# Two-layer modulated transformer backbone: Strassen feed-forward, gMLP and attention sublayers

A Trainium2 kernel in Tile, and a series of changes to it. Each change is traced through the code, then its result is given.

The kernel runs a two-layer backbone whose sublayers are feed-forward, gMLP and attention blocks, each closed by a gated residual and a normalisation. Operands are split into a high and a low part: ScalarE copies the high part, VectorE subtracts it to get the low part, and TensorE sums three products of the parts in PSUM. `split_later` queues the low subtraction in `self.lows`, and `flush` emits it. Weights, reloaded activations and modulation matrices come through small slot pools in SBUF, while modulation vectors are computed in steps that `fill` mixes into the main work. `Pinned` engines keep program order, and tracked dependencies on tiles order the rest.

## The inputs

The reference program's inputs, by name, type and shape:

~~~text
x: float32 [1, 512, 1024]
c: float32 [1, 1024]
ctx: float32 [1, 256, 1024]
c_ctx: float32 [1024]
w_mod: float32 [2, 1024, 9216]
b_mod: float32 [2, 9216]
ln_g: float32 [2, 3, 1024]
ln_b: float32 [2, 3, 1024]
ffn_w_in: float32 [2, 2, 1024, 5632]
ffn_w_out: float32 [2, 2, 2816, 1024]
gmlp_w_in: float32 [1, 1024, 6144]
gmlp_ln_g: float32 [1, 3072]
gmlp_ln_b: float32 [1, 3072]
gmlp_w_s: float32 [1, 8, 128, 128]
gmlp_b_s: float32 [1, 8, 128]
gmlp_w_out: float32 [1, 3072, 1024]
attn_w_qkv: float32 [1, 1024, 1536]
attn_q_norm: float32 [1, 128]
attn_k_norm: float32 [1, 128]
attn_w_o: float32 [1, 1024, 1024]
~~~

## The kernel

This version passes the check below. Parts that the changes do not touch are left out, as marked.

~~~python
from contextlib import ExitStack, contextmanager, nullcontext
import concourse.bass as bass
import concourse.tile as tile
from concourse import bass_isa, mybir
from concourse.masks import make_identity
F32 = mybir.dt.float32
F32R = mybir.dt.float32r
AF = mybir.ActivationFunctionType
ALU = mybir.AluOpType
AX = mybir.AxisListType
P = 128
D = 1024
KD = D // P
LAT = 512
CTX = 256
NB_LAT = LAT // P
NB_CTX = CTX // P
NB = NB_LAT + NB_CTX
TOK = LAT + CTX
DEPTH = 2
N_MOD = 9
D_FF = 2816
GMLP_HALF = 3072
GMLP_CH = GMLP_HALF // P
GMLP_GROUPS = 8
HEAD_DIM = 128
N_HEADS = 8
N_KV = 2
GRID_W = 64
ALPHA = (2.0 * DEPTH) ** 0.25
LN_EPS = 1e-5
Z_EPS = LN_EPS / ALPHA**2
RMS_EPS = 1e-6
FF = D_FF // P
W_BUFS = 8
RAW_BUFS = 6
MRAW_BUFS = 3
ZRAW_BUFS = 3
READ_LATER, TURN_LATER = 4, 7
FIRST_OPEN = [(2, 0), (3, 0), (4, 0)]
SECOND_OPEN = [(2, 1), (0, 0), (3, 1), (1, 0), (4, 1), (0, 1), (5, 0), (1, 1), (5, 1)]
OPEN = [(0, 0), (1, 0), (0, 1), (2, 0), (1, 1), (3, 0), (2, 1), (4, 0), (3, 1), (5, 0), (4, 1), (5, 1)]
OPENED = 6
KEPT, READ_BACK = 4, 10
KEPT_LAT, READ_BACK_LAT = 12, 9
AHEAD = 3
CLOSE, CLOSE_LAT = 6, 8
HALF = 3
HT = HALF * P
MOD_PLAN = [
# ... lines 51 to 58 left out
    def __init__(self, tc, engine):
        self.tc, self.engine = tc, engine
    def __getattr__(self, name):
        f = getattr(self.engine, name)
        def call(*args, **kwargs):
            return self.tc.keep_in_program_order(f(*args, **kwargs))
        return call
class Backbone:
    def __init__(self, tc, io):
        self.tc, self.nc, self.io = tc, tc.nc, io
        nc = tc.nc
        self.pe, self.dve, self.act = Pinned(tc, nc.tensor), nc.vector, nc.scalar
        self.sp, self.pool = Pinned(tc, nc.sync), Pinned(tc, nc.gpsimd)
    def run(self):
        tc = self.tc
        with (
            tc.tile_pool(name="const", bufs=1) as self.const,
            tc.tile_pool(name="main", bufs=1) as self.main,
            tc.tile_pool(name="small", bufs=2) as self.small,
            tc.tile_pool(name="dram", bufs=1, space=bass.MemoryType.DRAM) as self.dram,
# ... lines 79 to 82 left out
    def psum_layout(self, pairs):
        self.psum_stack.close()
        pool = self.tc.tile_pool(name=f"psum{pairs}", bufs=8 - 2 * pairs, space=bass.MemoryType.PSUM)
        self.psum, self.pairs = self.psum_stack.enter_context(pool), pairs
    def bank(self):
        return self.psum.tile([P, 512], F32, tag="ps", name="ps")
    def pair(self):
        return self.psum.tile([P, 1024], F32, tag="pp", bufs=self.pairs, name="pp")
    def box(self, name, dt=F32R):
        return self.main.tile([P, 3072], dt, tag="box", bufs=9, name=name)
    def q(self, *shape):
        return self.main.tile([P, *shape], F32, tag="q", bufs=6, name="q")
    def sm(self, shape, name, bufs=4, dt=F32):
        if shape == [P]:
            name, bufs = "s512", 3
        return self.small.tile([P, *shape], dt, tag=name, name=name, bufs=bufs)
    def mm(self, out, lhsT, rhs, start, stop, **kw):
        self.pe.matmul(out, lhsT, rhs, start=start, stop=stop, **kw)
    def tp(self, out, in_):
        n = in_.shape[0]
        self.pe.transpose(out, in_, self.ident[0:n, 0:n])
    def split(self, hi, lo, src):
        i = self.act.copy(hi, src)
        self.dve.tensor_tensor(lo, src, hi.bitcast(F32), ALU.subtract)
        return i.ins
    def split_later(self, hi, lo, src, key=None):
        self.act.copy(hi, src)
        self.lows.append((key, lambda: self.dve.tensor_tensor(lo, src, hi.bitcast(F32), ALU.subtract)))
    def flush(self):
        lows, self.lows = self.lows, []
        for _, f in lows:
            f()
    def slot(self, post, n=1, fills=0):
        self.flush()
        self.pump(n)
        if self.combining is not None:
            post()
            if next(self.combining, self) is self:
                self.combining = None
        else:
            self.fill(fills)
            post()
    def rstd(self, var, n, mul=None, eps=LN_EPS):
        ve = self.sm([n], f"ve{n}")
        rs = self.sm([n], f"rs{n}", 8 if n == 4 else 4)
        if mul is None:
            self.dve.tensor_scalar(ve, var, eps, None, ALU.add)
        else:
            self.dve.tensor_scalar(ve, var, mul, eps, ALU.mult, ALU.add)
        self.last_rstd = self.nc.gpsimd.tensor_tensor(rs, ve, self.mhalf[:, 0:1].to_broadcast([P, n]), ALU.pow).ins
        return rs
    def weight_order(self):
        io = self.io
        jobs = []
        def ffn(l, s, strassen=True, kernel_start=False):
            wi = io["ffn_w_in"][l, s].rearrange("(k p) f -> p k f", p=P)
            wo = io["ffn_w_out"][l, s]
            def cut(o, f, half):
                return wi[:, 4 * half : 4 * half + 4, o + f * P : o + f * P + P]
# ... lines 142 to 144 left out
            for f in range(FF):
                if strassen:
                    srcs = [cut(0, f, 0), cut(D_FF, f, 0), cut(D_FF, f, 1), cut(0, f, 1)]
                    jobs.append(("r" if f < OPENED else "s", srcs))
                else:
                    jobs.append(("u", [cut(o, f, half) for o in (0, D_FF) for half in range(2)]))
            if strassen:
                through(wo, FF)
            else:
                order = Acts.orders(FF, KEPT_LAT, READ_BACK_LAT)[0]
                out(wo, order[:-CLOSE_LAT], 1)
                out(wo, order[-CLOSE_LAT:], CLOSE_LAT)
        def piece(wo, f, half):
            return wo[f * P : f * P + P, half * 512 : half * 512 + 512]
        def out(wo, order, n):
            for x in range(0, len(order), n):
                jobs.append(("u", [piece(wo, f, half) for half in range(2) for f in order[x : x + n]]))
        def through(wo, n):
            for half, order in enumerate(Acts.orders(n, KEPT, READ_BACK)):
                jobs.append(("u", [piece(wo, f, half) for f in order]))
        wm = io["w_mod"][0].rearrange("(k p) f -> p k f", p=P)
# ... lines 166 to 192 left out
    def load_raw(self):
        while self.raw_live < RAW_BUFS and self.wsrc:
            src = self.wsrc.pop(0)
            raw = self.main.tile([P, 512], F32, tag="raw", bufs=RAW_BUFS, name="raw")
# ... lines 197 to 200 left out
    def take(self):
        self.load_raw()
        return self.wraw.pop(0)
    def drop(self, n):
        self.raw_live -= n
        self.load_raw()
    def sums(self):
        return self.main.tile([P, 512], F32, tag="sums", bufs=2, name="sums")
    def unit_of(self, src):
        w = self.main.tile([P, 2, 512], F32R, tag="w", bufs=W_BUFS, name="w")
        self.split_later(w[:, 0], w[:, 1], src, w)
        if not self.slots:
            self.flush()
        return w
# ... lines 215 to 246 left out
    def pump(self, most=9):
        while self.wlive + self.reserve < W_BUFS and most:
            w = next(self.unit, None)
            if w is None:
                return
            self.wready.append(w)
            self.wlive += 1
            most -= 1
    def weights(self, n):
        while len(self.wready) < n:
            assert self.wlive + self.reserve < W_BUFS
            self.pump(1)
        out, self.wready = self.wready[:n], self.wready[n:]
        if any(key is w for key, _ in self.lows for w in out):
            self.flush()
        return out
    def release(self, n):
        self.wlive -= n
    def filler_raw(self):
        while len(self.mraw) < MRAW_BUFS and self.mseq:
            raw = self.main.tile([P, 512], F32, tag="mraw", bufs=MRAW_BUFS, name="mraw")
            self.sp.dma_start(raw, self.mseq.pop(0))
            self.mraw.append(raw)
    def next_raw(self):
        self.filler_raw()
        return self.mraw.pop(0)
    def zplace(self):
        return self.main.tile([P, 512], F32, tag="zraw", bufs=ZRAW_BUFS, name="zraw")
    def acc(self):
        return self.main.tile([P, 512], F32, tag="acc", bufs=4, name="acc")
    def mod_unit(self, l, i):
        nc, io = self.nc, self.io
        nconds = self.nconds(l, i)
        m = self.mods[l, i] = self.dram.tile([2, D], F32, name=f"mod{l}{i}")
        for c in range(nconds):
            self.pool.dma_start(m[c : c + 1, :], io["b_mod"][l, i * D : i * D + D].unsqueeze(0))
        for half in range(2):
            accs = [self.acc() for _ in range(nconds)]
            for k in range(KD):
                raw, dve = self.next_raw(), self.dve
                for c in range(nconds):
                    cs = self.cs[:, c * KD + k : c * KD + k + 1]
                    if k:
                        dve.scalar_tensor_tensor(accs[c], raw, cs, accs[c], ALU.mult, ALU.add)
                    else:
                        dve.tensor_scalar(accs[c], raw, cs, None, ALU.mult)
                self.filler_raw()
                if k < KD - 1:
                    yield
            s = slice(half * 512, half * 512 + 512)
            for c in range(nconds):
                nc.gpsimd.partition_all_reduce(accs[c], accs[c], P, bass_isa.ReduceOp.add)
                nc.gpsimd.dma_start(m[c : c + 1, s], accs[c][0:1, :], accum_op=ALU.add)
            yield
        self.mod_sent.add((l, i))
        if i % 3 == 2:
            self.mod_done.add((l, i))
        elif {(l, i - i % 3), (l, i - i % 3 + 1)} <= self.mod_sent:
            self.later(READ_LATER, lambda: self.mod_columns(l, i - i % 3))
    def nconds(self, l, i):
        return 2 if (l, i) < (1, 5) else 1
    def mod_columns(self, l, i):
        n = self.nconds(l, i)
        srcs = [self.mods[l, x][c : c + 1, :] for c in range(n) for x in (i, i + 1)]
        view = self.modT[l][:, 0:n, i * KD : (i + 2) * KD]
        f = self.columns(view, [s.rearrange("o d -> (o d)") for s in srcs])
        assert TURN_LATER > READ_LATER
        def finish():
            f()
            self.mod_done.update({(l, i), (l, i + 1)})
        self.later(TURN_LATER - READ_LATER, finish)
    def later(self, n, f):
        self.pending.append([n, f])
    def residual(self, prev, nblocks):
        for b in range(nblocks):
            self.sp.dma_start(self.z[b], self.zsrc[b])
        if prev is None:
            return
        for half in range(2):
            s = slice(half * 512, half * 512 + 512)
            rows = []
            for name in ("ln_g", "ln_b"):
                row = self.zplace()
                src = self.io[name][prev[0], prev[1], s].unsqueeze(0)
                self.sp.dma_start(row, src.to_broadcast([P, 512]))
                rows.append(row)
            for _ in range(1 if half else 3):
                yield
            for b in range(nblocks):
                z = self.z[b][:, s]
                self.dve.tensor_tensor(z, z, rows[0], ALU.mult)
                self.dve.tensor_tensor(z, z, rows[1], ALU.add)
                yield
    def residual_begin(self, prev, nblocks):
        self.zsum = [self.dram.tile([P, D], F32, name=f"zsum{b}") for b in range(nblocks)]
        self.z_begun = {(b, half) for b in range(nblocks) for half in range(2)}
        bias = self.io["ln_b"][prev[0], prev[1]].unsqueeze(0).to_broadcast([P, D])
        for b in range(nblocks):
            self.pool.dma_start(self.zsum[b], bias)
        self.zgain = [self.acc(), self.acc()]
        for half, gain in enumerate(self.zgain):
            src = self.io["ln_g"][prev[0], prev[1], half * 512 : half * 512 + 512]
            self.sp.dma_start(gain, src.unsqueeze(0).to_broadcast([P, 512]))
        self.zseq = [(b, half) for half in range(2) for b in range(nblocks)]
        self.zraw = []
        self.z_raw()
    def z_raw(self):
        while len(self.zraw) < ZRAW_BUFS - 1 and self.zseq:
            b, half = self.zseq.pop(0)
            raw = self.zplace()
            self.sp.dma_start(raw, self.zsrc[b][:, half * 512 : half * 512 + 512])
            self.zraw.append((b, half, raw))
    def residual_step(self):
# ... lines 360 to 364 left out
    def add_to_z(self, b, half, src):
        s = slice(half * 512, half * 512 + 512)
        op = ALU.add if (b, half) in self.z_begun else ALU.bypass
        self.z_begun.add((b, half))
        self.nc.gpsimd.dma_start(self.zsum[b][:, s], src, accum_op=op)
    def begin_sublayer(self, n):
        mods = [self.mod_unit(*m) for m in MOD_PLAN[n]]
        self.mseq += [
            self.io["w_mod"][l, k * P : k * P + P, i * D + half * 512 : i * D + half * 512 + 512]
# ... lines 374 to 377 left out
        if n == 0:
            mods.insert(0, self.vectors_rest())
        self.filler = (s for u in mods for s in u)
    def fill(self, n=1):
        for _ in range(n):
            with self.behind():
                for x in self.pending:
                    x[0] -= 1
                due = [x for x in self.pending if x[0] < 0]
                self.pending = [x for x in self.pending if x[0] >= 0]
                for _, f in due:
                    f()
                next(self.filler, None)
# ... lines 391 to 396 left out
            yield
    def need(self, *units):
        for u in units:
            while u not in self.mod_done:
                self.fill()
    def load_gate(self, l, i, nblocks):
        self.need((l, i))
        gate = self.main.tile([P, 2, D], F32, tag="gate", bufs=1, name="gate")
        for c in range(2 if nblocks > NB_LAT else 1):
            self.sp.dma_start(gate[:, c], self.mods[l, i][c : c + 1, :].to_broadcast([P, D]))
        self.gate = gate
    def mod_vectors(self, l, i, nconds, prev):
        dve = self.dve
        A = self.sm([2, KD], "modA", 2)
        B = self.sm([2, KD], "modB", 2)
        shift = self.modT[l][:, 0:nconds, i * KD : (i + 1) * KD]
        scale = self.modT[l][:, 0:nconds, (i + 1) * KD : (i + 2) * KD]
        a, b = A[:, 0:nconds], B[:, 0:nconds]
        dve.tensor_scalar(a, scale, 1.0, None, ALU.add)
        r = prev * KD
        bT = self.lnT[:, 1, r : r + KD].unsqueeze(1).to_broadcast([P, nconds, KD])
        gT = self.lnT[:, 0, r : r + KD].unsqueeze(1).to_broadcast([P, nconds, KD])
        dve.tensor_tensor(b, a, bT, ALU.mult)
        dve.tensor_tensor(b, b, shift, ALU.add)
        dve.tensor_tensor(a, a, gT, ALU.mult)
        self.A, self.B = A, B
# ... lines 423 to 434 left out
    def new_comb(self, name):
        self.comb[name] = self.box("comb")[:, :].rearrange("p (x k t) -> p x k t", x=2, k=4)
    def h_part(self, b, half):
        s = slice(b * P, b * P + P)
        if self.kind == "s":
            c = self.comb["B21" if half else "B11"]
            return c[:, 0, :, s], c[:, 1, :, s]
        return self.h[0][half][:, :, s], self.h[1][half][:, :, s]
    def hk(self, x, k):
        return self.h[x][k // 4][:, k % 4]
    def h_transposes(self, b, half):
        ps = self.bank()
        for kk in range(4):
            k = half * 4 + kk
# ... lines 449 to 476 left out
    def make_h(self, b):
        banks = [self.h_transposes(b, half) for half in range(2)]
        for low in self.h_modulate((b, 0, banks[0], False), (b, 1, banks[1], True)):
            self.last_low = low().ins
    def combine(self):
# ... lines 482 to 486 left out
        def low(name, n, src):
            sub(part(name, 1, n), src, part(name, 0, n).bitcast(F32))
            if n == HALF - 1:
                self.made.add(name)
        h1, h2, t1, t4 = [], [], [], []
        for n in range(HALF):
# ... lines 493 to 507 left out
            t4.append(cut(self.main.tile([P, 512], F32, tag="mraw", bufs=MRAW_BUFS, name="t4")))
# ... lines 509 to 547 left out
    def norm_stats(self, st):
        mv = self.sm([2], "mv")
        self.dve.bn_aggr(mv, st)
        return mv, self.rstd(mv[:, 1:2], 1, eps=Z_EPS)
    def norm_bias(self, mv, rs):
        nb = self.sm([1], "nb")
        self.dve.scalar_tensor_tensor(nb, mv[:, 0:1], -1.0, rs, ALU.mult, ALU.mult)
        return nb
    def products(self, ps, b, acts, ws, first=True, last=True):
        n = len(acts)
        for f in range(n):
            ahi, alo = acts[f](b)
            w = ws[f]
            self.mm(ps, ahi, w[:, 0], first and f == 0, False)
            self.mm(ps, ahi, w[:, 1], False, False)
            self.mm(ps, alo, w[:, 0], False, last and f == n - 1)
# ... lines 564 to 570 left out
    def accumulate(self, b, half, acts, ws, factor):
        ps = self.bank()
        self.products(ps, b, acts, ws)
        self.add_to_z(b, half, self.gated(b, half, ps, factor))
    def add_gated(self, b, half, ps, factor, st):
        z = self.z[b][:, half * 512 : half * 512 + 512]
        self.dve.tensor_tensor(z, z, self.gated(b, half, ps, factor), ALU.add)
        self.dve.bn_stats(st[:, half], z)
    def close(self, b, banks, acts, ws, factor, st, first=True):
        n = len(acts)
        for half in range(2):
            self.products(banks[half], b, acts, ws[half * n : half * n + n], first)
        return [lambda half=half: self.add_gated(b, half, banks[half], factor, st) for half in range(2)]
    def stats(self, nblocks):
        st = self.sm([NB, 2, 6], "st", 1)
        return [st[:, b] for b in range(nblocks)]
    def out_proj(self, acts, l, i, factor, end, prev, gate_at=2):
        self.pin(True)
        n = acts.n
        orders = acts.orders(n, KEPT, READ_BACK)
        acts.feed(0, 3)
        self.new_z(NB)
        residual = iter(())
        st = self.stats(NB)
        banks, adds = {}, []
        for half, order in enumerate(orders):
            body = n - CLOSE * half
            for x in range(body):
                f = order[x]
                (w,) = self.weights(1)
                for b in range(NB):
                    if not x:
                        if half:
                            z = self.z[b][:, 0:512]
                            adds.append((b, z, self.gated(b, 0, banks[b], factor)))
                        banks[b] = self.bank()
                    self.products(banks[b], b, [acts.of(f)], [w], x == 0, x == n - 1)
                    if b == 2:
                        self.flush()
                        self.pump(1)
                        acts.prepare(half, x + AHEAD)
                self.release(1)
                self.flush()
                if not half and x == 1:
                    residual = self.residual(prev, NB)
                    next(residual, None)
                if not half and x == gate_at:
                    self.load_gate(l, i + 2, NB)
                if adds and x:
                    b, z, tmp = adds.pop(0)
                    self.dve.tensor_tensor(z, z, tmp, ALU.add)
                    self.dve.bn_stats(st[b][:, 0], z)
                else:
                    next(residual, None)
                if not half or x > 3:
                    acts.feed(half, 3 - half)
                if half or x < n - 2:
                    self.fill(1)
        for _ in residual:
            pass
        rest = [acts.of(f) for f in orders[1][n - CLOSE :]]
        ws = self.weights(CLOSE)
        self.flush()
        self.pump()
        self.pin(False)
        def closing(b):
            self.products(banks[b], b, rest, ws, False)
            if b == NB - 1:
                self.release(CLOSE)
                self.pump()
            return [lambda: self.add_gated(b, 1, banks[b], factor, st[b])], st[b]
        end.run(NB, closing)
    def out_proj_latent(self, acts, l, i, factor, end, prev):
# ... lines 644 to 646 left out
        self.new_z(NB_LAT)
        residual = iter(())
        banks = {}
        for x in range(n - CLOSE_LAT):
            ws = self.weights(2)
            for b in range(NB_LAT):
                for half in range(2):
                    if not x:
                        banks[b, half] = self.bank()
                    self.products(banks[b, half], b, [acts.of(order[x])], ws[half : half + 1], x == 0, False)
                if b % 2:
                    self.flush()
                    self.pump(1)
                    if b == 1:
                        acts.prepare(0, x + AHEAD + 1)
                        next(residual, None)
            self.release(2)
            acts.feed(0, 4)
            if x == 1:
                residual = self.residual(prev, NB_LAT)
                next(residual, None)
                self.load_gate(l, i + 2, NB_LAT)
        for _ in residual:
            pass
        st = self.stats(NB_LAT)
        end.begin(NB_LAT)
        x = n - CLOSE_LAT + AHEAD + 1
        ws = self.weights(CLOSE_LAT)
        rest = order[n - CLOSE_LAT :]
        for b in range(NB_LAT):
            for k in range(0, CLOSE_LAT, 2):
                fs = rest[k : k + 2]
                self.products(banks[b, 0], b, [acts.of(f) for f in fs], ws[k : k + 2], False, k == CLOSE_LAT - 2)
                if not b:
                    acts.feed(0, 4)
                    for _ in range(2):
                        acts.prepare(0, x)
                        x += 1
                self.flush()
                if b == NB_LAT - 1:
                    self.release(2)
                    self.pump(2)
            self.add_gated(b, 0, banks[b, 0], factor, st[b])
        self.flush()
        ws = self.weights(CLOSE_LAT)
        self.flush()
        self.pin(False)
        def closing(b):
            self.products(banks[b, 1], b, [acts.of(f) for f in rest], ws, False)
            return [lambda: self.add_gated(b, 1, banks[b, 1], factor, st[b])], st[b]
        end.last(NB_LAT, closing)
    def hook(self):
        if self.hooks:
            self.hooks.pop(0)()
    def product(self, ps, name, go_on=False):
# ... lines 702 to 705 left out
        for k in range(4):
            s = slice(k * P, k * P + P)
            first, last = not go_on and k == 0, k == 3
            kw = dict(skip_group_check=True) if go_on else {}
# ... lines 710 to 712 left out
    def part_bank(self):
        return self.bank()[:, 0:HT]
    def open_half(self, f, half):
        if not half:
# ... lines 717 to 720 left out
            self.product(b1, "B11")
            return lambda: self.act.copy(v, b1)
        v, g, b1 = self.begun[f]
        self.begun[f] = v, g
        self.product(b1, "B21", True)
        return lambda: self.act.activation(g, b1, AF.Silu)
    def new_pieces(self, f):
        if f in (0, 2):
            if f == 2:
                t = self.main.tile([P, 4, HT], F32, tag="gate", bufs=1, name="pieces")
# ... lines 731 to 743 left out
    def tile_strassen(self, place, opened, fills):
        act, dve = self.act, self.dve
        T1, T2 = slice(0, HT), slice(HT, TOK)
        temp = lambda: self.q(512)[:, 0:HT]
        def step(ps, name, post, go_on=False, fills=0):
            self.product(ps, name, go_on)
            self.slot(post, 2, fills)
            self.release(1)
# ... lines 752 to 770 left out
        def first():
            add(c, v, b4)
            to = g if m is None else m[:, T1]
            dve.tensor_tensor(to, g, c, ALU.mult)
            done(T1, to)
# ... lines 776 to 794 left out
    def pin(self, on):
        self.flush()
        self.slots = on
        self.dve = Pinned(self.tc, self.nc.vector) if on else self.nc.vector
        self.act = Pinned(self.tc, self.nc.scalar) if on else self.nc.scalar
# ... lines 800 to 811 left out
        def part(n, cols):
            for x in range(2):
                self.in_proj(banks[n][x][:, cols], ws[n][2 * x : 2 * x + 2], cols)
# ... lines 815 to 828 left out
        def gate_part(pg):
            s = self.q(512)
            self.act.activation(s, pg, AF.Silu)
            return s
        def up_part(m, done, s, pu):
            to = s if m is None else m
            self.dve.tensor_tensor(to, s, pu, ALU.mult)
            done(cols, to)
# ... lines 837 to 894 left out
    def gmlp(self, l, i, nblocks, end, prev):
        nc, io, dve, act = self.nc, self.io, self.dve, self.act
        CC = GMLP_HALF // 512
        spill = [self.dram.tile([TOK, 512], F32, name=f"v_spill{cc}") for cc in range(CC)]
        vst = [self.const.tile([P, CC, 6], F32, name=f"vst{b}") for b in range(NB)]
# ... lines 900 to 903 left out
        def load_ws(g):
            if g < GMLP_GROUPS:
                wg = ws_raw[g] = self.sm([P], "w_s")
                self.sp.dma_start(wg, io["gmlp_w_s"][0, g])
        def group(g):
# ... lines 909 to 913 left out
            wT = self.main.tile([P, 2, P], F32R, tag="sums", bufs=2, name="w_sT")
# ... lines 915 to 962 left out
        var = self.const.tile([P, NB], F32, name="v_var")
        mean = self.const.tile([P, NB], F32, name="v_mean")
# ... lines 965 to 970 left out
        nb = self.const.tile([P, NB], F32, name="v_nb")
# ... lines 972 to 991 left out
        for j in range(GMLP_CH):
# ... lines 993 to 1004 left out
            mix = spatial(vn, wT)
            if j and j + 1 < GMLP_CH:
                us.append(project())
            banks = us.pop(0)
            fetch(j + 2)
            m, done = acts.place(j)
            base = self.sm([P], "base", 2)
            dve.scalar_tensor_tensor(base, r, self.sguT[:, GMLP_CH + j : GMLP_CH + j + 1], bs, ALU.mult, ALU.add)
            gain = self.sguT[:, j : j + 1]
            S, u = sbox[:, 2 * (j % 2)], sbox[:, 2 * (j % 2) + 1]
            S3 = S.rearrange("p (b t) -> p b t", t=P)
            base3 = base[:, :].unsqueeze(1).to_broadcast([P, 2, P])
            for step in range(2):
                for bb in range(NB // 2):
# ... lines 1019 to 1022 left out
                    )
            if j + 1 < GMLP_CH:
                vns.append(normed(NB if j else 3))
            for x, ps in enumerate(banks):
                cols = slice(x * HT, x * HT + HT)
                act.activation(u[:, cols], ps, AF.Gelu)
                to = (u if m is None else m)[:, cols]
                dve.tensor_tensor(to, u[:, cols], S[:, cols], ALU.mult)
                done(cols, to)
                self.flush()
            with nullcontext() if j else self.tc.issue_after(self.last_split):
                self.pump()
            self.fill(int(0 < j < GMLP_CH - 1))
        self.out_proj(acts, l, i, 1.0, end, prev)
    def rms(self, x, nh):
        sq = self.q(512)[:, 0 : nh * P]
        self.act.activation(sq, x, AF.Square)
        ss = self.sm([nh], f"ss{nh}")
        self.dve.tensor_reduce(ss, sq.rearrange("p (h d) -> p h d", d=P), AX.X, ALU.add)
        return self.rstd(ss, nh, mul=1.0 / HEAD_DIM, eps=RMS_EPS)
    def rope(self, x, b):
        dve = self.dve
        t = self.rope_t[:, b].unsqueeze(1).to_broadcast([P, N_KV, 2, 64])
        w = self.q(2, N_KV, 2, 64)
        x1, x2 = x[:, :, 0:64], x[:, :, 64:128]
        for n, y in enumerate((x1, x2)):
            dve.tensor_tensor(w[:, n], y.unsqueeze(2).to_broadcast([P, N_KV, 2, 64]), t, ALU.mult)
        dve.tensor_tensor(x1, w[:, 0, :, 0], w[:, 1, :, 1], ALU.subtract)
        dve.tensor_tensor(x2, w[:, 0, :, 1], w[:, 1, :, 0], ALU.add)
    def rope_tables(self):
        self.rope_q = []
        for n in range(2):
            t = self.main.tile([P, NB_LAT, 2, 64], F32, tag="sums", bufs=2, name="rope_q")
            g = self.qk_gain[:, 0, n * 64 : n * 64 + 64].unsqueeze(1).to_broadcast([P, NB_LAT, 64])
            for x in range(2):
                self.dve.tensor_tensor(t[:, :, x], self.rope_t[:, :, x], g, ALU.mult)
            self.rope_q.append(t)
    def rope_gain(self, x, b):
        dve = self.dve
        w = [self.q(4, 2, 64) for _ in range(2)]
        x1, x2 = x[:, :, 0:64], x[:, :, 64:128]
        for n, y in enumerate((x1, x2)):
            t = self.rope_q[n][:, b].unsqueeze(1).to_broadcast([P, 4, 2, 64])
            dve.tensor_tensor(w[n], y.unsqueeze(2).to_broadcast([P, 4, 2, 64]), t, ALU.mult)
        dve.tensor_tensor(x1, w[0][:, :, 0], w[1][:, :, 1], ALU.subtract)
        dve.tensor_tensor(x2, w[0][:, :, 1], w[1][:, :, 0], ALU.add)
    def transposed(self, src, dst):
        n = len(src)
        ps = self.bank()
        for x in range(n):
            self.tp(ps[:, x * P : x * P + P], src[x])
        view = ps[:, 0 : n * P].rearrange("p (n t) -> p n t", t=P)
        return lambda: self.split(dst[0], dst[1], view)
    def attention(self, l, i, nblocks, end, prev):
        nc, io, dve, act = self.nc, self.io, self.dve, self.act
# ... lines 1078 to 1081 left out
        def kv_out(b, ps):
            act.copy(ks[:, b], ps[:, 0:256])
            for h in range(N_KV):
                self.split(vv[:, h, 0, b], vv[:, h, 1, b], ps[:, 256 + h * P : 256 + h * P + P])
# ... lines 1086 to 1100 left out
        def q_proj(half, **kw):
            self.token_proj(
                range(NB_LAT),
                lambda b, ps: act.copy(q_tok[half][b], ps[:, :].rearrange("p (h d) -> p h d", d=P)),
                1,
                **kw,
            )
        def q_norm(half, b):
            q = q_tok[half][b]
            q_rs[half, b] = self.rms(q.rearrange("p h d -> p (h d)"), 4)
            self.rope_gain(q, b)
        def new_qT(half, p):
            box = self.box("qT")
            qT[half, p] = box[:, 0:2048].rearrange("p (x h t) -> p x h t", x=2, h=4)
            boxes.append(box)
            o_t[len(boxes) - 1] = box[:, 2048:3072].rearrange("p (x t) -> p x t", x=2)
# ... lines 1117 to 1162 left out
        GROUPS = ((0, 4), (4, NB))
# ... lines 1164 to 1172 left out
        def values(pr):
            h, b = units[2 * pr]
            v = vv[:, h // 4]
            po = self.bank()[:, 0 : 2 * P]
            for t0, t1 in ((0, 3), (3, NB)):
                for t in range(t0, t1):
# ... lines 1179 to 1184 left out
            if h >= 4 and h not in o_t:
                o = ((h - 4) % 2) * 1024
                o_t[h] = boxes[(h - 4) // 2][:, o : o + 1024].rearrange("p (x t) -> p x t", x=2)
            c = slice(b * P, b * P + 2 * P)
            self.split(o_t[h][:, 0, c], o_t[h][:, 1, c], po)
            yield
        def outputs(kv):
            return [
                lambda b, o=o_t[4 * kv + h]: (o[:, 0, b * P : b * P + P], o[:, 1, b * P : b * P + P])
                for h in range(4)
            ]
        def first_scores():
            for b in range(2):
                q_transposed(0, b)
            for n in range(AHEAD):
                state[n] = softmax(*scores(n))
        AHEAD, PAIRS = 3, 2
        state, o_t, qT, boxes, q_rs = {}, {}, {}, [], {}
        q_proj(0)
        new_qT(0, 0)
        self.psum_layout(PAIRS)
        q1 = self.main.tile([P, NB_LAT, 4, P], F32, tag="gate", bufs=1, name="q_tok")
        q_tok.append([q1[:, b] for b in range(NB_LAT)])
        for x in range(N_KV):
            k_transposed(x)
        for b in range(2):
            q_norm(0, b)
        q_proj(1, between=first_scores)
        for b in range(2, NB_LAT):
            q_norm(0, b)
        new_qT(0, 1)
        for b in (2, 3):
# ... lines 1217 to 1222 left out
        def step():
            if queue and next(queue[0], self) is self:
                queue.pop(0)
                step()
        for n in range(len(units)):
            if n < 12 and n % 3 == 1:
                q_norm(1, n // 3)
            if n + AHEAD < len(units):
                sc = scores(n + AHEAD)
                todo = probs(n, state.pop(n))
                for f in todo:
                    f()
                state[n + AHEAD] = softmax(*sc)
            else:
                for f in probs(n, state.pop(n)):
# ... lines 1238 to 1260 left out
        for b in range(nblocks):
            self.sp.dma_start(self.z[b], self.zsum[b])
        st = self.stats(nblocks)
        def closing(b):
            if b == 1:
                while queue:
                    step()
            banks = [self.bank(), self.bank()]
            return self.close(b, banks, outputs(1), wo, 1.0, st[b]), st[b]
        end.run(NB_LAT, closing)
        self.release(8)
    def setup(self):
        nc, io, const = self.nc, self.io, self.const
        self.ident = const.tile([P, P], F32, name="ident")
        make_identity(nc, self.ident)
        one = const.tile([P, 1], F32, name="one")
        nc.gpsimd.memset(one, 1.0)
        self.mhalf = const.tile([P, 1], F32, name="mhalf")
        nc.gpsimd.memset(self.mhalf, -0.5)
        self.cs = const.tile([P, 2 * KD], F32, name="cs")
        self.modT = [const.tile([P, 2, N_MOD * KD], F32, name=f"modT{l}") for l in range(DEPTH)]
        self.lnT = const.tile([P, 2, DEPTH * 3 * KD], F32, name="lnT")
        self.sguT = const.tile([P, 2 * GMLP_CH], F32, name="sguT")
        self.qk_gain = const.tile([P, 2, P], F32, name="qk_gain")
        self.ones = const.tile([P, P], F32R, name="ones")
        self.bT = const.tile([P, 2 * KD], F32, name="bT")
        steps = [
            self.columns(self.cs, [io["c"][0], io["c_ctx"]], AF.Silu),
            self.columns(self.bT, [io["b_mod"][0, 0 : 2 * D]]),
        ]
        self.dve.tensor_copy(self.ones, one[:, :].to_broadcast([P, P]))
        for f in steps:
            f()
        self.csr = const.tile([P, KD, 4], F32R, name="csr")
        cs = self.cs[:, :].rearrange("p (c k) -> p k c", k=KD)
        self.last_split = self.split(self.csr[:, :, 0:2], self.csr[:, :, 2:4], cs)
    def columns(self, dst, srcs, func=None):
        rows = self.sm([P], "rows", 2)
        n = 0
        for s in srcs:
            s = s.rearrange("(k p) -> k p", p=P)
            self.sp.dma_start(rows[n : n + s.shape[0], :], s)
            n += s.shape[0]
        def finish():
            ps = self.bank()
            self.tp(ps[:, 0:n], rows[0:n, :])
            if func is None:
                src = ps[:, 0:n]
                if len(dst.shape) == 3:
                    src = src.rearrange("p (a b) -> p a b", a=dst.shape[1])
                self.dve.tensor_copy(dst, src)
            else:
                self.act.activation(dst, ps[:, 0:n], func)
        return finish
    def vectors_rest(self):
        io = self.io
        def read(*args):
            self.later(READ_LATER, self.columns(*args))
        for t, name in enumerate(("ln_g", "ln_b")):
            read(self.lnT[:, t], [io[name].rearrange("l j d -> (l j d)")])
        for t, name in enumerate(("attn_q_norm", "attn_k_norm")):
            self.sp.dma_start(self.qk_gain[:, t], io[name].to_broadcast([P, P]))
        def rest():
            read(self.sguT, [io["gmlp_ln_g"][0], io["gmlp_ln_b"][0]])
            self.dve.tensor_scalar(self.qk_gain[:, 0], self.qk_gain[:, 0], HEAD_DIM ** -0.5, None, ALU.mult)
        self.later(READ_LATER + 1, rest)
        yield
    def start(self):
        io, act, dve = self.io, self.act, self.dve
        Q = D // 4
        self.new_h("s")
        A = self.A = self.sm([2, KD], "modA", 2)
        B = self.B = self.modT[0][:, :, 0:KD]
        self.new_z(NB)
        for q in range(4):
            for b in range(HALF):
                c = slice(q * Q, q * Q + Q)
                self.nc.gpsimd.dma_start(self.z[b][:, c], io["x"][0, b * P : b * P + P, c])
        def gemv(q):
# ... lines 1340 to 1373 left out
            def finish():
                for x, ps in enumerate(banks):
                    k = 2 * q + x
                    h32 = self.h32[:, k // 4, k % 4]
                    sc, bi = A[:, 0, k : k + 1], B[:, 0, k : k + 1]
                    if x == 0:
                        act.activation(h32, ps[:, 0:HT], AF.Identity, bias=bi, scale=sc)
                    else:
                        dve.tensor_scalar(h32, ps[:, 0:HT], sc, bi, ALU.mult, ALU.add)
                    c = self.comb["B11" if k < 4 else "B21"]
                    self.split(c[:, 0, k % 4], c[:, 1, k % 4], h32)
# ... lines 1385 to 1434 left out
class Acts:
    def __init__(self, k, n, ntok, keep, back, name):
        self.k, self.n, self.ntok, self.back = k, n, ntok, back
        self.per, self.keep, self.free = 3072 // (2 * ntok), keep, n - keep
        self.dram = [k.dram.tile([P, ntok], F32, name=f"{name}{f}") for f in range(self.free)]
# ... lines 1440 to 1443 left out
    def orders(n, keep, back):
        kept, free = list(range(n - keep, n)), list(range(n - keep))
        return kept + free, free[-back:] + free[:-back] + kept
    def parts(self):
        box = self.k.box("acts")
        return box[:, :].rearrange("p (n x t) -> p n x t", n=self.per, x=2)
# ... lines 1450 to 1456 left out
            def done(cols, src):
                if cols.stop == self.ntok:
                    k.pool.dma_start(self.dram[f], to)
# ... lines 1460 to 1465 left out
    def feed(self, half, most):
        wanted = self.wanted[half]
        while len(self.raw) < most and wanted:
            f = wanted.pop(0)
            parts = []
            for o in range(0, self.ntok, self.width):
                raw = self.k.q(512)[:, 0 : self.width]
                cols = slice(o, o + self.width)
                self.k.sp.dma_start(raw, self.dram[f][:, cols])
                parts.append((cols, raw))
            self.raw[f] = parts
    def prepare(self, half, x):
        if x >= self.n:
            return
        f = self.order[half][x]
        if f in self.raw:
            if f % self.per == 0 or not self.fresh:
                self.box, self.fresh = self.parts(), self.per
            m = self.at[f] = self.box[:, self.per - self.fresh]
            self.fresh -= 1
            for cols, raw in self.raw.pop(f):
                self.k.split_later(m[:, 0, cols], m[:, 1, cols], raw)
    def of(self, f):
        m = self.at[f]
        return lambda b: (m[:, 0, b * P : b * P + P], m[:, 1, b * P : b * P + P])
class End:
    def __init__(self, k, n, l, j, nxt):
        self.k, self.n, self.l, self.j, self.nxt = k, n, l, j, nxt
    def begin(self, nblocks):
        k = self.k
        for _ in k.filler:
            pass
        if self.nxt is None:
            rows = k.box("rows", F32)
            self.g, self.b = rows[:, 0:D], rows[:, D : 2 * D]
            for t, name in ((self.g, "ln_g"), (self.b, "ln_b")):
                k.sp.dma_start(t, k.io[name][self.l, self.j].unsqueeze(0).to_broadcast([P, D]))
            return
        f, l, i, blocks, kind = self.nxt
        k.need((l, i), (l, i + 1))
        k.mod_vectors(l, i, 1 if kind == "l" else 2, self.l * 3 + self.j)
        k.new_h("s" if kind == "s" else "c", LAT if kind == "l" else TOK)
        k.zhat = [k.dram.tile([P, D], F32, name=f"zhat{self.n}_{b}") for b in range(blocks)]
        self.early = HALF if kind == "s" else NB_LAT
    def run(self, nblocks, close):
        self.begin(nblocks)
        (self.last if self.nxt is None else self.inner)(nblocks, close)
        self.k.zsrc = self.k.zhat
# ... lines 1514 to 1577 left out
def backbone(tc, io):
    Backbone(tc, io).run()
_INS = [
# ... lines 1581 to 1592 left out
def kernel(**inputs):
# ... lines 1594 to 1598 left out
    for name in _INS + ["rope"]:
        a = rope_table() if name == "rope" else np.ascontiguousarray(inputs[name])
        arrays[f"in_{name}_dram"] = a
        io[name] = nc.dram_tensor(
            f"in_{name}_dram", a.shape, mybir.dt.from_np(a.dtype), kind="ExternalInput"
        ).ap()
    io["out"] = nc.dram_tensor("out_0_dram", (1, LAT, D), F32, kind="ExternalOutput").ap()
# ... lines 1606 to 1610 left out
~~~

## The check

Each version is built for the chip and then run in the instruction-level simulator with its race detector on. The run must end, and the outputs must be finite and agree with the reference within bounds. A version can fail by a data race (a PSUM bank conflict among them), a semaphore race, a deadlock, NaN or inf, wrong values, a read of memory that it has not written, or a refusal by the build. The simulator fills memory that was never written with NaN and refuses most reads of bytes that still belong to an earlier tile. Tile gives a tile its slot at its first write; tiles of one tag take their slots in the order in which the code first writes them, while other ready work may be reordered; a deadlock over slots is found when the kernel is built.

## Change 1, to the kernel above

~~~diff
--- before.py
+++ after.py
@@ -330,7 +330,7 @@
                 src = self.io[name][prev[0], prev[1], s].unsqueeze(0)
                 self.sp.dma_start(row, src.to_broadcast([P, 512]))
                 rows.append(row)
-            for _ in range(1 if half else 3):
+            for _ in range(2 if half else 4):
                 yield
             for b in range(nblocks):
                 z = self.z[b][:, s]
@@ -626,8 +626,6 @@
                     acts.feed(half, 3 - half)
                 if half or x < n - 2:
                     self.fill(1)
-        for _ in residual:
-            pass
         rest = [acts.of(f) for f in orders[1][n - CLOSE :]]
         ws = self.weights(CLOSE)
         self.flush()
@@ -658,7 +656,7 @@
                     self.flush()
                     self.pump(1)
                     if b == 1:
-                        acts.prepare(0, x + AHEAD + 1)
+                        acts.prepare(0, x + AHEAD)
                         next(residual, None)
             self.release(2)
             acts.feed(0, 4)
@@ -666,23 +664,21 @@
                 residual = self.residual(prev, NB_LAT)
                 next(residual, None)
                 self.load_gate(l, i + 2, NB_LAT)
-        for _ in residual:
-            pass
         st = self.stats(NB_LAT)
         end.begin(NB_LAT)
-        x = n - CLOSE_LAT + AHEAD + 1
+        x = n - CLOSE_LAT + AHEAD
         ws = self.weights(CLOSE_LAT)
         rest = order[n - CLOSE_LAT :]
         for b in range(NB_LAT):
             for k in range(0, CLOSE_LAT, 2):
                 fs = rest[k : k + 2]
                 self.products(banks[b, 0], b, [acts.of(f) for f in fs], ws[k : k + 2], False, k == CLOSE_LAT - 2)
+                self.flush()
                 if not b:
                     acts.feed(0, 4)
                     for _ in range(2):
                         acts.prepare(0, x)
                         x += 1
-                self.flush()
                 if b == NB_LAT - 1:
                     self.release(2)
                     self.pump(2)
~~~

The change lengthens the waits in `residual`, drops the loops that drain it in both projections, and in `out_proj_latent` prepares acts one step later and flushes before preparing. Two things are to be checked: whether `out_proj_latent` calls `next(residual, None)` often enough to finish every half of `z` before `add_gated`, and whether `flush` writes each low part `prepare` queues before `products` reads it.

In `out_proj_latent`, `n` is `FF` = 22, so the first loop makes 22 − 8 = 14 trips. `residual` is created and advanced once at the end of trip 1, then once in each of trips 2 to 13: 13 calls. The generator now yields 4 + 4 + 2 + 4 = 14 times, and a block's work stands before its yield. The step for `z[3][:, 512:1024]` never runs, so that half reaches `add_gated` without `ln_g` and `ln_b`. This touches only values, which are compared after the run has ended.

`prepare` queues each low part in `self.lows`; only `flush` emits it. Trip 13 prepares position 16, and its flush at `b` = 3 covers it. In the closing loop at `b` = 0, `k` = 0 multiplies positions 14 and 15, flushes, then prepares 17 and 18 and leaves both low parts queued.

At `k` = 2, `products` reads positions 16 and 17 before the next `self.flush()`. Position 17's `m[:, 1]`, in the `acts` box, has no write yet. Its bytes still belong to the slot's earlier tile, and the read is refused.

Verdict: it reads memory that it has not written, or goes out of bounds.

Result: the version read memory that it had not written, or went out of bounds.

~~~text
RuntimeError: Attempt to read data for sbuf tensor acts_26099 (id: 3341) accessed memory that's potentially conflicting with
  - pT_22076 (line 92, 
~~~

## Change 2, to the kernel above

~~~diff
--- before.py
+++ after.py
@@ -1,7 +1,7 @@
 from contextlib import ExitStack, contextmanager, nullcontext
 import concourse.bass as bass
 import concourse.tile as tile
-from concourse import bass_isa, mybir
+from concourse import mybir
 from concourse.masks import make_identity
 F32 = mybir.dt.float32
 F32R = mybir.dt.float32r
@@ -37,6 +37,7 @@
 MRAW_BUFS = 3
 ZRAW_BUFS = 3
 READ_LATER, TURN_LATER = 4, 7
+PARTIAL = 16
 FIRST_OPEN = [(2, 0), (3, 0), (4, 0)]
 SECOND_OPEN = [(2, 1), (0, 0), (3, 1), (1, 0), (4, 1), (0, 1), (5, 0), (1, 1), (5, 1)]
 OPEN = [(0, 0), (1, 0), (0, 1), (2, 0), (1, 1), (3, 0), (2, 1), (4, 0), (3, 1), (5, 0), (4, 1), (5, 1)]
@@ -275,11 +276,8 @@
     def acc(self):
         return self.main.tile([P, 512], F32, tag="acc", bufs=4, name="acc")
     def mod_unit(self, l, i):
-        nc, io = self.nc, self.io
         nconds = self.nconds(l, i)
-        m = self.mods[l, i] = self.dram.tile([2, D], F32, name=f"mod{l}{i}")
-        for c in range(nconds):
-            self.pool.dma_start(m[c : c + 1, :], io["b_mod"][l, i * D : i * D + D].unsqueeze(0))
+        m = self.mods[l, i] = self.dram.tile([nconds, P, D], F32, name=f"mod{l}{i}")
         for half in range(2):
             accs = [self.acc() for _ in range(nconds)]
             for k in range(KD):
@@ -293,26 +291,43 @@
                 self.filler_raw()
                 if k < KD - 1:
                     yield
-            s = slice(half * 512, half * 512 + 512)
             for c in range(nconds):
-                nc.gpsimd.partition_all_reduce(accs[c], accs[c], P, bass_isa.ReduceOp.add)
-                nc.gpsimd.dma_start(m[c : c + 1, s], accs[c][0:1, :], accum_op=ALU.add)
+                self.pool.dma_start(m[c, :, half * 512 : half * 512 + 512], accs[c])
             yield
-        self.mod_sent.add((l, i))
-        if i % 3 == 2:
-            self.mod_done.add((l, i))
-        elif {(l, i - i % 3), (l, i - i % 3 + 1)} <= self.mod_sent:
-            self.later(READ_LATER, lambda: self.mod_columns(l, i - i % 3))
+        bias = self.io["b_mod"][l, i * D : i * D + D].unsqueeze(0).unsqueeze(0)
+        def fold(n):
+            if n == P:
+                self.pool.dma_start(m[:, 0:1], bias.to_broadcast([nconds, 1, D]), accum_op=ALU.add, max_dma_last_dim=4096)
+            else:
+                self.pool.dma_start(m[:, 0:n], m[:, n : 2 * n], accum_op=ALU.add, max_dma_last_dim=4096)
+            if n > (1 if i % 3 == 2 else PARTIAL):
+                self.later(0, lambda: fold(n // 2))
+                return
+            self.mod_sent.add((l, i))
+            if i % 3 == 2:
+                self.mod_done.add((l, i))
+            elif {(l, i - i % 3), (l, i - i % 3 + 1)} <= self.mod_sent:
+                self.later(0, lambda: self.mod_columns(l, i - i % 3))
+        self.later(0, lambda: fold(P))
     def nconds(self, l, i):
         return 2 if (l, i) < (1, 5) else 1
     def mod_columns(self, l, i):
         n = self.nconds(l, i)
-        srcs = [self.mods[l, x][c : c + 1, :] for c in range(n) for x in (i, i + 1)]
-        view = self.modT[l][:, 0:n, i * KD : (i + 2) * KD]
-        f = self.columns(view, [s.rearrange("o d -> (o d)") for s in srcs])
-        assert TURN_LATER > READ_LATER
+        rows = []
+        for c in range(n):
+            for x in (i, i + 1):
+                row = self.sm([P], "rows", 4)
+                src = self.mods[l, x][c, 0:PARTIAL].rearrange("r (k p) -> (r k) p", p=P)
+                self.sp.dma_start(row, src)
+                rows.append(row)
         def finish():
-            f()
+            ps = self.bank()
+            for x, row in enumerate(rows):
+                self.tp(ps[:, x * P : x * P + P], row)
+            for c in range(n):
+                src = ps[:, 2 * c * P : 2 * (c + 1) * P].rearrange("p (x r k) -> p x k r", x=2, r=PARTIAL)
+                dst = self.modT[l][:, c, i * KD : (i + 2) * KD].rearrange("p (x k) -> p x k", x=2)
+                self.dve.tensor_reduce(dst, src, AX.X, ALU.add)
             self.mod_done.update({(l, i), (l, i + 1)})
         self.later(TURN_LATER - READ_LATER, finish)
     def later(self, n, f):
@@ -403,7 +418,7 @@
         self.need((l, i))
         gate = self.main.tile([P, 2, D], F32, tag="gate", bufs=1, name="gate")
         for c in range(2 if nblocks > NB_LAT else 1):
-            self.sp.dma_start(gate[:, c], self.mods[l, i][c : c + 1, :].to_broadcast([P, D]))
+            self.sp.dma_start(gate[:, c], self.mods[l, i][c, 0:1].to_broadcast([P, D]))
         self.gate = gate
     def mod_vectors(self, l, i, nconds, prev):
         dve = self.dve
@@ -1295,7 +1310,7 @@
         cs = self.cs[:, :].rearrange("p (c k) -> p k c", k=KD)
         self.last_split = self.split(self.csr[:, :, 0:2], self.csr[:, :, 2:4], cs)
     def columns(self, dst, srcs, func=None):
-        rows = self.sm([P], "rows", 2)
+        rows = self.sm([P], "rows", 4)
         n = 0
         for s in srcs:
             s = s.rearrange("(k p) -> k p", p=P)
~~~

The change replaces `partition_all_reduce` with accumulating DMA folds in DRAM, and has `mod_columns` transpose and sum the `PARTIAL` remaining rows. Two things are to be checked: whether the `s512` slots that `sm` gives `[P]` tiles suffice for all the rows `mod_columns` holds until `finish`, and whether each `fold` of `m` lands before the next fold, `mod_columns` or `load_gate` reads its rows.

For `shape == [P]`, `sm` sets `name, bufs = "s512", 3`, whatever count is passed. `nconds` is 2 for every `(l, i)` below `(1, 5)`, so `mod_columns` makes 2 × 2 = 4 rows. Each is read only by `self.tp(ps[:, x * P : x * P + P], row)` in `finish`, which `later` with 3 runs four fills on.

Rows 0 to 2 take the three slots. The fourth `self.sp.dma_start(row, src)` needs row 0's slot, which is free only after row 0's transpose. `self.sp` is `Pinned`, so the loads traced later, `filler_raw` and `Acts.feed` among them, stay behind that DMA. `self.pe` is `Pinned` too, so the transpose stays behind the products traced in between. The products wait for loads, the loads for the fourth row, the fourth row for the transpose, and the transpose for the products. The circle is closed when the kernel is built.

The folds are accumulating DMAs over overlapping rows of one tile `m`. The tracked dependencies put a completion wait between them, as the Trainium skill's DMA page asks, and the readers come after the last fold.

Verdict: it deadlocks.

Result: the version deadlocked.

~~~text
DeadlockException: Deadlock detected!
Tile s512_7135 (needed by I-7136, InstDMACopy from kernel.py::65) is waiting for a slot of tag 's512' (without tag= or offset=, a tile's tag is its name) of pool 'small' (bufs=3); all of that tag's slots are held by s512_7129, s512_7131, s512_7133.
If the tiles on a line above must be live at the same time, raise bufs= for their tag or give some of them another tag.
  line 1621, in kernel: with tile.TileContext(nc) as tc:
~~~

## Change 3, to the kernel above

~~~diff
--- before.py
+++ after.py
@@ -330,7 +330,7 @@
                 src = self.io[name][prev[0], prev[1], s].unsqueeze(0)
                 self.sp.dma_start(row, src.to_broadcast([P, 512]))
                 rows.append(row)
-            for _ in range(1 if half else 3):
+            for _ in range(2 if half else 4):
                 yield
             for b in range(nblocks):
                 z = self.z[b][:, s]
@@ -626,8 +626,6 @@
                     acts.feed(half, 3 - half)
                 if half or x < n - 2:
                     self.fill(1)
-        for _ in residual:
-            pass
         rest = [acts.of(f) for f in orders[1][n - CLOSE :]]
         ws = self.weights(CLOSE)
         self.flush()
@@ -666,8 +664,6 @@
                 residual = self.residual(prev, NB_LAT)
                 next(residual, None)
                 self.load_gate(l, i + 2, NB_LAT)
-        for _ in residual:
-            pass
         st = self.stats(NB_LAT)
         end.begin(NB_LAT)
         x = n - CLOSE_LAT + AHEAD + 1
@@ -1032,7 +1028,6 @@
                 self.flush()
             with nullcontext() if j else self.tc.issue_after(self.last_split):
                 self.pump()
-            self.fill(int(0 < j < GMLP_CH - 1))
         self.out_proj(acts, l, i, 1.0, end, prev)
     def rms(self, x, nh):
         sq = self.q(512)[:, 0 : nh * P]
@@ -1202,6 +1197,8 @@
         state, o_t, qT, boxes, q_rs = {}, {}, {}, [], {}
         q_proj(0)
         new_qT(0, 0)
+        for b in range(NB_LAT):
+            q_norm(0, b)
         self.psum_layout(PAIRS)
         q1 = self.main.tile([P, NB_LAT, 4, P], F32, tag="gate", bufs=1, name="q_tok")
         q_tok.append([q1[:, b] for b in range(NB_LAT)])
~~~

The change lengthens the waits in `residual`, drops the loops that drain it, removes a `fill` from `gmlp`, and adds a `q_norm(0, b)` loop before `psum_layout` in `attention`. Two things are to be checked: whether each `q_tok[0][b]` receives the in-place `rope_gain` exactly once, and whether `out_proj_latent` advances `residual` through every half of `z` before `add_gated` uses it.

`q_proj(0)` copies its PSUM results into `q_tok[0][b]`. `q_norm(0, b)` takes `q_rs[0, b]` from `self.rms` of that tile, then calls `rope_gain`, whose last two instructions write `x1` and `x2`, views of the same tile. The new loop does this for `b` = 0 to 3. The older loops, `for b in range(2):` and `for b in range(2, NB_LAT):`, still call `q_norm(0, b)`, and `q_proj(1, between=first_scores)` refills only `q_tok[1]`.

Each `q_tok[0][b]` is therefore rewritten twice. The second call replaces `q_rs[0, b]` by the statistic of already rotated data and multiplies by `rope_q` again: the gain and the rotation are each applied twice. Half 1 gets one call per block, at `n` = 1, 4, 7 and 10. Dependencies order both calls, so nothing races; the scores of half 0 are wrong.

In `out_proj_latent`, 22 − 8 = 14 trips advance `residual` 13 times, against 4 + 4 + 2 + 4 = 14 yields. `z[3][:, 512:1024]` misses `ln_g` and `ln_b`, a second fault. That projection ends in `end.last`, after attention has already spoiled its input.

Verdict: it gives wrong values.

Result: the version gave wrong values.

~~~text
output 0 (1, 512, 1024): relative error 2.267e-01 (under 2e-2 is asked for); farthest at (0, 359, 322): -1.4929587841033936 for 1.4054332971572876
~~~
